# Tensor engine goes straight from stream to close, the trace bank is zeroed by a Vector memset, and the end-of-copies wait moves to the sync engine

A Trainium2 kernel in Tile, reviewed for correctness before it was run.

## The reference

~~~python
import numpy as np
def setup_inputs():
    B, N = 8, 2176
    return {
        "a": np.random.randn(B, N, N).astype(np.float32),
        "b": np.random.randn(B, N, N).astype(np.float32),
    }
def reference(a, b):
    prod = np.matmul(a, b)
    traces = np.diagonal(prod, axis1=1, axis2=2).sum(axis=-1)
    return traces.astype(np.float32)
import numpy as _np_drawn
_drawn = setup_inputs
def setup_inputs():
    _np_drawn.random.seed(228853995)
    return _drawn()
~~~

## The kernel before

This version passed the check below.

~~~python
from contextlib import ExitStack
import concourse.bass as bass
import concourse.tile as tile
from concourse import mybir
from concourse.ordered_engine_set import OrderedEngineSet
from concourse._compat import with_exitstack
class Counted:
    def __init__(self, nc, name):
        self.sem, self.count = nc.alloc_semaphore(name), 0
    def by(self, ins, n=1):
        ins.then_inc(self.sem, n)
        self.count += n
        return self.count
@with_exitstack
def tile_matmul_trace_kernel(
    ctx: ExitStack,
    tc: tile.TileContext,
    a: bass.AP,
    b: bass.AP,
    out: bass.AP,
):
    nc = tc.nc
    P = 128
    BATCH, N, N2 = a.shape
    assert N == N2 and N % P == 0
    NT = N // P
    SIX, FIVE = 6, 5
    TWICE = 2 * SIX
    assert TWICE + FIVE == NT
    LAST = BATCH - 1
    FIRST = 2
    bf16 = mybir.dt.bfloat16
    f32 = mybir.dt.float32
    MUL, ADD = mybir.AluOpType.mult, mybir.AluOpType.add
    SLOTS = 3
    ON_TENSOR, TAKEN, CLOSE = 4, 3, 6
    SHARE = N - ON_TENSOR * P
    def sbuf(name, shape, dtype):
        return nc.alloc_sbuf_tensor(name, shape, dtype).ap()
    def psum(name, shape):
        return nc.alloc_psum_tensor(name, shape, f32).ap()
    at = sbuf("at", [P, NT, N], bf16)
    a_six = sbuf("a_six", [P, TWICE, N], bf16)
    rows_b = sbuf("rows_b", [P, NT, N], bf16)
    five, b_six = rows_b[:, 0:FIVE, :], rows_b[:, FIVE:, :]
    identity32 = sbuf("identity32", [P, P], f32)
    identity16 = sbuf("identity16", [P, P], bf16)
    ones = sbuf("ones", [P, 1], f32)
    sums = sbuf("sums", [P, TAKEN * BATCH], f32)
    late = sbuf("late", [P, 8], f32)
    ends = sbuf("ends", [P, 2], f32)
    diagonal = sbuf("diagonal", [P, P], bf16)
    result = sbuf("result", [P, BATCH], f32)
    slots = [psum(f"aT{k}", [P, 8, P]) for k in range(SLOTS)]
    trace_ps = psum("trace", [P, 4 * P])[:, 0:P]
    total = psum("total", [P, 4 * P])[0:1, 0:TAKEN * BATCH]
    groups = [(0, SIX, FIVE), (SIX * P, SIX, FIVE + SIX), (TWICE * P, FIVE, 0)]
    def tiles_of(rows, start, m):
        words = rows.bitcast(f32)
        dst = at[:, :, start:start + P * m].rearrange("q v (p r) -> q v p r", r=m)
        pairs, singles = [], []
        for first, bm, v in groups:
            if bm % 2 == 0:
                for t in range(bm // 2):
                    pairs.append((v + 2 * t, first // 2 + t, bm // 2))
            else:
                singles += [(v + r, first + r, bm) for r in range(bm)]
        for v, c0, step in pairs:
            yield (
                [(f32, r, words[:, r, c0:c0 + step * (P - 1) + 1:step]) for r in range(m)],
                dst[:, v:v + 2, :, :],
                lambda ps: ps[:, 0:m, :].bitcast(bf16).rearrange("q r (p s) -> q s p r", s=2),
            )
        each = 16 // m
        for at0 in range(0, len(singles), each):
            some = singles[at0:at0 + each]
            yield (
                [
                    (bf16, n * m + r, rows[:, r, c0:c0 + step * (P - 1) + 1:step])
                    for n, (_, c0, step) in enumerate(some) for r in range(m)
                ],
                dst[:, some[0][0]:some[0][0] + len(some), :, :],
                lambda ps, k=len(some): ps.bitcast(bf16).rearrange("q a b -> q (a b)")[
                    :, 0:k * m * P
                ].rearrange("q (n r p) -> q n p r", r=m, p=P),
            )
    six_tiles = [
        t for g in range(2)
        for t in tiles_of(a_six[:, g * SIX:(g + 1) * SIX, :], g * SIX * P, SIX)
    ]
    five_tiles = list(tiles_of(five, TWICE * P, FIVE))
    tiles = five_tiles + six_tiles
    EACH, HEAD = len(tiles), len(five_tiles)
    NECK = HEAD + len(six_tiles) // 2
    on_vector = [n for n in range(EACH) if n % 4 == 3]
    on_scalar = [n for n in range(EACH) if n not in on_vector]
    assert HEAD - 1 in on_vector and on_scalar[-1] == EACH - 1
    UPTO_HEAD = 1 + on_vector.index(HEAD - 1)
    def flat(t):
        return t.rearrange("p r k -> p (r k)")
    def six(src):
        return src[0:TWICE * P, :].rearrange("(g p r) k -> p g (r k)", g=2, r=SIX)
    def rows_of(src, start, m, r0, r1):
        return src[start:start + P * m, :].rearrange("(p r) k -> p (r k)", r=m)[:, r0 * N:r1 * N]
    by_twos = "p (g r) k -> p g (r k)"
    class Piece:
        def __init__(self, v0, v1, lo=0, hi=N):
            self.v0, self.v1, self.lo, self.hi = v0, v1, lo, hi
            start, m, base = next(g for g in groups if g[2] <= v0 < g[2] + g[1])
            r0, r1 = v0 - base, v1 - base
            assert r1 <= m and (v1 - v0 == 1 or (lo, hi) == (0, N))
            self.dst = flat(rows_b[:, v0:v1, :])[:, lo:hi + (v1 - v0 - 1) * N]
            src = b[LAST, start:start + P * m, :].rearrange("(p r) k -> p (r k)", r=m)
            self.src = src[:, r0 * N + lo:(r1 - 1) * N + hi]
    END = NT - 1
    pieces = [
        Piece(0, 5), Piece(5, 9), Piece(9, 11), Piece(11, 13), Piece(13, 14), Piece(14, 15),
        Piece(15, 16), Piece(END, NT, 6 * P, N), Piece(END, NT, 2 * P, 6 * P), Piece(END, NT, 0, 2 * P),
    ]
    whole = [piece for piece in pieces if piece.v1 < NT]
    long, middle, short = pieces[len(whole):]
    def counted(name):
        return Counted(nc, name)
    def semaphore(name):
        return nc.alloc_semaphore(name)
    d_a6, d_a5, d_b6, d_b5 = (counted(f"load_{x}") for x in ("a6", "a5", "b6", "b5"))
    d_a12, d_row = counted("load_a12"), counted("load_row")
    d_late = [counted(f"late{n}") for n in range(len(pieces))]
    zeros, ready, rounded = counted("zeros"), counted("ready"), counted("rounded")
    moved, clear = semaphore("moved"), semaphore("clear")
    for_scalar, for_vector = semaphore("for_scalar"), semaphore("for_vector")
    free = [semaphore(f"free{k}") for k in range(SLOTS)]
    uses = [len(range(k, EACH, SLOTS)) for k in range(SLOTS)]
    landed = semaphore("landed")
    scalar_done, vector_done = counted("scalar_done"), counted("vector_done")
    product, added = counted("product"), counted("added")
    parts, summed, resulted = counted("parts"), counted("summed"), counted("resulted")
    stored = counted("stored")
    gp, act, sp, dve, pe = nc.gpsimd, nc.scalar, nc.sync, nc.vector, nc.tensor
    words = flat(b_six[:, 0:2 * FIRST, :].bitcast(f32))
    def fetch(count, dst, src):
        count.by(gp.dma_start(out=dst, in_=src), 16)
    for r, issuer in enumerate((act, sp)):
        load = issuer.dma_start(
            out=words[:, r * N:(r + 1) * N], in_=rows_of(a[0], TWICE * P, FIVE, r, r + 1),
        )
        tc.no_tile_sem_insts.add(load.ins.name)
        d_row.by(load, 16)
    tc.close()
    tc.compile()
    fetch(d_a5, flat(five[:, FIRST:, :]), rows_of(a[0], TWICE * P, FIVE, FIRST, FIVE))
    fetch(d_a6, a_six.rearrange(by_twos, g=2), six(a[0]))
    for k in range(SLOTS):
        sp.sem_inc(free[k], 1 + uses[k])
    sp.sem_inc(clear)
    for n in range(BATCH):
        sp.wait_ge(d_a5.sem, 16 * (n + 1))
        if n == 0:
            sp.wait_ge(rounded.sem, 1)
        sp.sem_inc(moved)
        sp.wait_ge(d_a6.sem, 16 * (n + 1))
        sp.sem_inc(moved)
        if n == LAST:
            sp.wait_ge(d_a12.sem, 16)
        sp.sem_inc(moved)
    for k, piece in enumerate(whole):
        sp.wait_ge(d_late[k].sem, 16)
        sp.sem_inc(landed, piece.v1 - piece.v0)
    for n in range(BATCH):
        if n == 0:
            gp.wait_ge(zeros.sem, 2)
            for t in (identity32, identity16):
                ready.by(gp.affine_select(
                    out=t, in_=t, compare_op=mybir.AluOpType.not_equal, fill=1.0, base=0,
                    pattern=[[-1, P]], channel_multiplier=1,
                ))
        else:
            gp.wait_ge(product.sem, 2 * n - 1)
            fetch(d_a5, flat(five), rows_of(a[n], TWICE * P, FIVE, 0, FIVE))
            gp.wait_ge(scalar_done.sem, n)
            if n < LAST:
                fetch(d_a6, a_six.rearrange(by_twos, g=2), six(a[n]))
            else:
                for g, load in enumerate((d_a6, d_a12)):
                    fetch(
                        load, flat(a_six[:, g * SIX:(g + 1) * SIX, :]),
                        rows_of(a[n], g * SIX * P, SIX, 0, SIX),
                    )
        gp.wait_ge(for_vector, len(on_vector) * n + UPTO_HEAD)
        if n < LAST:
            fetch(d_b5, flat(five), rows_of(b[n], TWICE * P, FIVE, 0, FIVE))
            if n:
                gp.wait_ge(product.sem, 2 * n)
            fetch(d_b6, b_six.rearrange(by_twos, g=2), six(b[n]))
            continue
        for k, piece in enumerate(pieces):
            if k == 1:
                gp.wait_ge(product.sem, 2 * n)
            fetch(d_late[k], piece.dst, piece.src)
    act.wait_ge(d_row.sem, 16 * FIRST)
    rounded.by(act.copy(out=flat(five[:, 0:FIRST, :]), in_=words))
    with nc.Fori(0, BATCH, engines=OrderedEngineSet([act.engine])):
        act.wait_ge(clear, 1).then_inc(clear, -1)
        for k, t in enumerate(on_scalar):
            _, dst, view = tiles[t]
            act.wait_ge(for_scalar, 1 + k)
            ins = act.copy(out=dst, in_=view(slots[t % SLOTS]))
            ins.then_inc(free[t % SLOTS] if t != on_scalar[-1] else scalar_done.sem, 1)
        act.wait_ge(for_scalar, len(on_scalar)).then_inc(for_scalar, -len(on_scalar))
    ready.by(dve.memset(ones, 1.0))
    for t in (identity32, identity16):
        zeros.by(dve.memset(t, 0.0))
    zeros.by(dve.memset(diagonal, 0.0))
    dve.memset(sums, 0.0)
    def multiply_reduce(x, y, acc, out=None):
        return dve.tensor_tensor_reduce(
            out=x if out is None else out, in0=x, in1=y, scale=1.0, scalar=0.0,
            op0=MUL, op1=ADD, accum_out=acc,
        )
    once = nc.alloc_register(dve.engine, "once")
    dve.reg_mov(once, 1)
    with nc.Fori(
        0, dve.snap(once, min_val=1, max_val=BATCH), engines=OrderedEngineSet([dve.engine]),
        hint_back_edge=True,
    ):
        for n in range(BATCH):
            for k, t in enumerate(on_vector):
                _, dst, view = tiles[t]
                if k == 0 and n:
                    dve.wait_ge(product.sem, 2 * n).then_inc(clear, 1)
                dve.wait_ge(for_vector, len(on_vector) * n + k + 1)
                ins = dve.tensor_copy(out=dst, in_=view(slots[t % SLOTS]))
                if t != on_vector[-1]:
                    ins.then_inc(free[t % SLOTS], 1)
                else:
                    vector_done.by(ins)
            dve.wait_ge(vector_done.sem, n + 1).then_inc(free[on_vector[-1] % SLOTS], 1)
            dve.wait_ge(scalar_done.sem, n + 1).then_inc(free[on_scalar[-1] % SLOTS], 1)
            if n == LAST:
                continue
            for k, (load, t, v0) in enumerate(((d_b5, five, 0), (d_b6, b_six, FIVE))):
                dve.wait_ge(load.sem, 16 * (n + 1))
                product.by(multiply_reduce(
                    flat(at[:, v0:v0 + t.shape[1], :]), flat(t), sums[:, TAKEN * n + k:TAKEN * n + k + 1],
                ))
        taken = TAKEN * LAST
        for k, piece in enumerate(pieces):
            if piece is middle:
                continue
            if piece is whole[-1]:
                dve.wait_ge(parts.sem, k)
                parts.by(dve.reduce_sum(
                    out=sums[:, taken:taken + 1], in_=late[:, 0:k], axis=mybir.AxisListType.X,
                ))
            place = {whole[-1]: 1, long: 2}.get(piece)
            if piece is short:
                acc = ends[:, 0:1]
            else:
                acc = late[:, k:k + 1] if place is None else sums[:, taken + place:taken + place + 1]
            end = piece.hi if piece is short else N - CLOSE * P if piece is long else SHARE
            dve.wait_ge(d_late[k].sem, 16)
            x, y = (t[:, piece.v0:piece.v1, piece.lo:end] for t in (at, rows_b))
            parts.by(multiply_reduce(x, y, acc))
        dve.wait_ge(added.sem, 1)
        parts.by(multiply_reduce(identity32, trace_ps, ends[:, 1:2], out=diagonal))
        dve.wait_ge(summed.sem, 1)
        resulted.by(dve.reduce_sum(
            out=result[:1, :], in_=total.rearrange("o (b n) -> o b n", n=TAKEN),
            axis=mybir.AxisListType.X,
        ))
    alone = OrderedEngineSet([pe.engine])
    with nc.Fori(0, 2, engines=alone) as turn:
        fork = nc.cur_bb
        pe.br_eq(turn, 1, on_true="close", on_false="stream")
        with nc.body("close", valid_engines=alone):
            last = on_scalar[-1] % SLOTS
            pe.wait_ge(free[last], 1 + uses[last])
            pe.matmul(trace_ps, diagonal, diagonal, start=True, stop=False)
            x, y = flat(at), flat(rows_b)
            with nc.Fori(SHARE, SHARE + END * N, N, engines=alone) as first:
                pe.wait_ge(landed, 1).then_inc(landed, -1)
                for c in range(ON_TENSOR):
                    block = bass.ds(first + c * P, P)
                    pe.matmul(trace_ps, x[:, block], y[:, block], start=False, stop=False)
            for k, piece in enumerate(pieces):
                if piece in (long, middle):
                    pe.wait_ge(d_late[k].sem, 16)
                    for c in range(N - CLOSE * P if piece is long else piece.lo, piece.hi, P):
                        block = slice(END * N + c, END * N + c + P)
                        ins = pe.matmul(
                            trace_ps, x[:, block], y[:, block],
                            start=False, stop=piece is middle and c + P == piece.hi,
                        )
            added.by(ins)
            pe.br("meet")
        with nc.body("stream", valid_engines=alone):
            pe.wait_ge(ready.sem, 3)
            with nc.Fori(0, BATCH, engines=alone, hint_back_edge=True):
                for n, (moves, _, _) in enumerate(tiles):
                    use, k = divmod(n, SLOTS)
                    ps = slots[k]
                    if n == 0:
                        pe.wait_ge(moved, 1)
                    if use:
                        pe.wait_ge(free[k], 1 + use)
                    else:
                        pe.wait_ge(free[k], 1 + uses[k]).then_inc(free[k], -uses[k])
                    if n == HEAD:
                        pe.wait_ge(moved, 2)
                    elif n == NECK:
                        pe.wait_ge(moved, 3).then_inc(moved, -3)
                    for dtype, place, src in moves:
                        if dtype == f32:
                            last = pe.transpose(ps[:, place, :], src, identity32)
                        else:
                            ps16 = ps.bitcast(bf16).rearrange("q a b -> q (a b)")
                            last = pe.transpose(ps16[:, place * P:(place + 1) * P], src, identity16)
                    last.then_inc(for_vector if n in on_vector else for_scalar, 1)
            pe.br("meet")
        nc.switch_bb("meet", parent=fork)
    pe.wait_ge(parts.sem, len(whole) + 2)
    pe.matmul(total, ones, sums, start=True, stop=False)
    pe.wait_ge(parts.sem, len(whole) + 4)
    summed.by(pe.matmul(total[:, TAKEN * LAST:TAKEN * LAST + 2], ones, ends, start=False, stop=True))
    sp.wait_ge(resulted.sem, 1)
    stored.by(sp.dma_start(
        out=out.rearrange("(a b) -> a b", a=1), in_=result[:1, :],
    ), 16)
    sp.wait_ge(stored.sem, 16)
_INS = ['a', 'b']
_OUTS = [((8,), 'float32')]
def kernel(**inputs):
    import numpy as _np
    import concourse.bacc as _bacc
    import concourse.tile as _tile
    from concourse import mybir as _mybir
    from concourse.bass_utils import run_bass_kernel_spmd as _run
    nc = _bacc.Bacc("TRN2", target_bir_lowering=False, num_devices=1)
    arrays, args = {}, []
    for name in _INS:
        a = _np.ascontiguousarray(inputs[name])
        if a.dtype.kind in "iu":
            a = a.astype(_np.int64)
        arrays[f"in_{name}_dram"] = a
        args.append(nc.dram_tensor(f"in_{name}_dram", a.shape, _mybir.dt.from_np(a.dtype), kind="ExternalInput").ap())
    for i, (shape, dtype) in enumerate(_OUTS):
        dt = _mybir.dt.from_np(_np.dtype(dtype))
        args.append(nc.dram_tensor(f"out_{i}_dram", shape, dt, kind="ExternalOutput").ap())
    with _tile.TileContext(nc) as tc:
        tile_matmul_trace_kernel(tc, *args)
    r = _run(nc, [arrays], core_ids=[0])
    got = tuple(r.results[0][f"out_{i}_dram"] for i in range(len(_OUTS)))
    return got[0]
~~~

## The change

The change removes the two-turn loop around the Tensor engine's program: it now branches to "stream", from there to "close", and from there to "meet". The zero matmul that opened the accumulation group is replaced by an early Vector `memset` of `trace_ps`, so every accumulating matmul runs with `start=False`. The wait for the last batch's copies into `at` moves to the sync engine, ahead of the `landed` increments, and the Tensor engine inherits that order through `landed`.

~~~diff
--- before.py
+++ after.py
@@ -162,8 +162,10 @@
         sp.sem_inc(moved)
         if n == LAST:
             sp.wait_ge(d_a12.sem, 16)
         sp.sem_inc(moved)
+    last = on_scalar[-1] % SLOTS
+    sp.wait_ge(free[last], 1 + uses[last])
     for k, piece in enumerate(whole):
         sp.wait_ge(d_late[k].sem, 16)
         sp.sem_inc(landed, piece.v1 - piece.v0)
     for n in range(BATCH):
@@ -209,9 +211,9 @@
         act.wait_ge(for_scalar, len(on_scalar)).then_inc(for_scalar, -len(on_scalar))
     ready.by(dve.memset(ones, 1.0))
     for t in (identity32, identity16):
         zeros.by(dve.memset(t, 0.0))
-    zeros.by(dve.memset(diagonal, 0.0))
+    zeros.by(dve.memset(trace_ps, 0.0))
     dve.memset(sums, 0.0)
     def multiply_reduce(x, y, acc, out=None):
         return dve.tensor_tensor_reduce(
             out=x if out is None else out, in0=x, in1=y, scale=1.0, scalar=0.0,
@@ -268,57 +270,53 @@
             out=result[:1, :], in_=total.rearrange("o (b n) -> o b n", n=TAKEN),
             axis=mybir.AxisListType.X,
         ))
     alone = OrderedEngineSet([pe.engine])
-    with nc.Fori(0, 2, engines=alone) as turn:
-        fork = nc.cur_bb
-        pe.br_eq(turn, 1, on_true="close", on_false="stream")
-        with nc.body("close", valid_engines=alone):
-            last = on_scalar[-1] % SLOTS
-            pe.wait_ge(free[last], 1 + uses[last])
-            pe.matmul(trace_ps, diagonal, diagonal, start=True, stop=False)
-            x, y = flat(at), flat(rows_b)
-            with nc.Fori(SHARE, SHARE + END * N, N, engines=alone) as first:
-                pe.wait_ge(landed, 1).then_inc(landed, -1)
-                for c in range(ON_TENSOR):
-                    block = bass.ds(first + c * P, P)
-                    pe.matmul(trace_ps, x[:, block], y[:, block], start=False, stop=False)
-            for k, piece in enumerate(pieces):
-                if piece in (long, middle):
-                    pe.wait_ge(d_late[k].sem, 16)
-                    for c in range(N - CLOSE * P if piece is long else piece.lo, piece.hi, P):
-                        block = slice(END * N + c, END * N + c + P)
-                        ins = pe.matmul(
-                            trace_ps, x[:, block], y[:, block],
-                            start=False, stop=piece is middle and c + P == piece.hi,
-                        )
-            added.by(ins)
-            pe.br("meet")
-        with nc.body("stream", valid_engines=alone):
-            pe.wait_ge(ready.sem, 3)
-            with nc.Fori(0, BATCH, engines=alone, hint_back_edge=True):
-                for n, (moves, _, _) in enumerate(tiles):
-                    use, k = divmod(n, SLOTS)
-                    ps = slots[k]
-                    if n == 0:
-                        pe.wait_ge(moved, 1)
-                    if use:
-                        pe.wait_ge(free[k], 1 + use)
+    fork = nc.cur_bb
+    pe.br("stream")
+    with nc.body("close", valid_engines=alone):
+        x, y = flat(at), flat(rows_b)
+        with nc.Fori(SHARE, SHARE + END * N, N, engines=alone) as first:
+            pe.wait_ge(landed, 1).then_inc(landed, -1)
+            for c in range(ON_TENSOR):
+                block = bass.ds(first + c * P, P)
+                pe.matmul(trace_ps, x[:, block], y[:, block], start=False, stop=False)
+        for k, piece in enumerate(pieces):
+            if piece in (long, middle):
+                pe.wait_ge(d_late[k].sem, 16)
+                for c in range(N - CLOSE * P if piece is long else piece.lo, piece.hi, P):
+                    block = slice(END * N + c, END * N + c + P)
+                    ins = pe.matmul(
+                        trace_ps, x[:, block], y[:, block],
+                        start=False, stop=piece is middle and c + P == piece.hi,
+                    )
+        added.by(ins)
+        pe.br("meet")
+    with nc.body("stream", valid_engines=alone):
+        pe.wait_ge(ready.sem, 3)
+        with nc.Fori(0, BATCH, engines=alone, hint_back_edge=True):
+            for n, (moves, _, _) in enumerate(tiles):
+                use, k = divmod(n, SLOTS)
+                ps = slots[k]
+                if n == 0:
+                    pe.wait_ge(moved, 1)
+                if use:
+                    pe.wait_ge(free[k], 1 + use)
+                else:
+                    pe.wait_ge(free[k], 1 + uses[k]).then_inc(free[k], -uses[k])
+                if n == HEAD:
+                    pe.wait_ge(moved, 2)
+                elif n == NECK:
+                    pe.wait_ge(moved, 3).then_inc(moved, -3)
+                for dtype, place, src in moves:
+                    if dtype == f32:
+                        last = pe.transpose(ps[:, place, :], src, identity32)
                     else:
-                        pe.wait_ge(free[k], 1 + uses[k]).then_inc(free[k], -uses[k])
-                    if n == HEAD:
-                        pe.wait_ge(moved, 2)
-                    elif n == NECK:
-                        pe.wait_ge(moved, 3).then_inc(moved, -3)
-                    for dtype, place, src in moves:
-                        if dtype == f32:
-                            last = pe.transpose(ps[:, place, :], src, identity32)
-                        else:
-                            ps16 = ps.bitcast(bf16).rearrange("q a b -> q (a b)")
-                            last = pe.transpose(ps16[:, place * P:(place + 1) * P], src, identity16)
-                    last.then_inc(for_vector if n in on_vector else for_scalar, 1)
-            pe.br("meet")
-        nc.switch_bb("meet", parent=fork)
+                        ps16 = ps.bitcast(bf16).rearrange("q a b -> q (a b)")
+                        last = pe.transpose(ps16[:, place * P:(place + 1) * P], src, identity16)
+                last.then_inc(for_vector if n in on_vector else for_scalar, 1)
+        pe.br("close")
+    nc.switch_bb("meet", parent=fork)
     pe.wait_ge(parts.sem, len(whole) + 2)
     pe.matmul(total, ones, sums, start=True, stop=False)
     pe.wait_ge(parts.sem, len(whole) + 4)
     summed.by(pe.matmul(total[:, TAKEN * LAST:TAKEN * LAST + 2], ones, ends, start=False, stop=True))
~~~

## The check

The check is the build for the chip, then a run in the instruction-level simulator with its race detector on. The run must end, and the outputs must be finite and agree with the reference within bounds. The ways it can end:

A. it passes
B. a data race: two accesses to the same memory (SBUF, PSUM or DRAM) that nothing orders
C. a semaphore race: a wait that different increments can meet, or an increment or clear that is not ordered with a wait and can change what the wait sees
D. deadlock or hang: instructions wait on each other for ever, whether the build finds the cycle, the simulator stops, or the run times out
E. NaN or inf turns up in an output or on the way
F. wrong values: finite, but they differ from the reference by more than the check allows
G. a read of memory that was never written or still holds another tile's data, or an access out of bounds
H. the build refuses the kernel: no space, an operand or instruction that the hardware rules do not allow, or a check of the builder such as low-precision accumulation
I. the chip stops the program with an error

## The review, before the run

**Constants.** The five rows give 8 tiles and each six-row group gives 9, so EACH = 26, HEAD = 8 and NECK = 17. Vector takes tiles 3, 7, 11, 15, 19 and 23; Scalar takes the other 20, ending with tile 25. Hence `last` = 25 % 3 = 1 and `uses[1]` = 9.

**The moved wait, least trusted.** `sp.wait_ge(free[last], 1 + uses[last])` waits for `free[1] >= 10`. This semaphore is not monotone. It is 10 at the start and returns to 10 at the end of every batch. At tile 1 of each batch the Tensor engine runs `pe.wait_ge(free[k], 1 + uses[k]).then_inc(free[k], -uses[k])`, taking it from 10 to 1.

The old wait was on the Tensor engine, after its own eighth subtraction, so only batch 7's increments could meet it. On sync that order has to come from somewhere else. Sync arrives after `d_a5`, `d_a6` and `d_a12` for batch 7.

The gpsimd engine issues those loads after `product >= 13` and `scalar_done >= 7`. Both are facts of batch 6, and by product 13 `free[1]` already stands at 10 again. Sync's first `moved` increment of batch 7 lets the Tensor engine start, but nothing returns from tile 1 to sync before the new wait.

So the wait can be met by batch 6's value of 10 before the subtraction, or by batch 7's ninth increment after it. The first `d_late` wait would have supplied the order, because gpsimd issues that load after `for_vector >= 44`, past tile 7 of batch 7. It stands after the new line, not before it.

In likely timing, a12 (about 6.7 MB) lands long after tile 1, so the numbers would come out right. A detector that checks order would still see a subtraction and a wait on different engines with no path between them. In the old version every semaphore that is lowered (`free`, `moved`, `clear`, `for_scalar`, `landed`) was waited on only by the engine that lowers it. This line is the first exception. If the stale value were taken, `landed` would no longer cover the last copies into `at`, a data race behind the semaphore race.

**Other places.**
- Trace bank: three slots of 4 KiB take six banks, and `trace` and `total` take one each, so nothing else writes that bank. As the Trainium skill's page on PSUM states, zero memory with no `first_mm` gives the same sum whether the written bits are set or clear. The memset covers all 128 × 128 fp32 words.
- Memset before first matmul: later Vector increments carry it, the same chain that ordered the old `diagonal` memset. `zeros` still counts three and gpsimd still needs two.
- `diagonal` is now only an output, so leaving it unwritten is harmless.
- `landed`: the whole pieces add 5+4+2+2+1+1+1 = 16, and the loop makes END = 16 trips.
- `at` and `rows_b`: Vector works in place below `SHARE` and the Tensor engine reads above it. In the last row the split at columns 2P, 6P and N − 6P is unchanged.
- Closing group: the last `middle` block carries `stop=True` and `added`. Vector reads `trace_ps` after `added`.
- Deadlock: the final `free[1]` increment needs nothing that sync does later, so the new wait ends.
- Branches: "stream", then "close", then "meet" runs each once. `fork` is now a block shared by all engines, with only the Tensor engine branching. That carries a small build risk, but blocks limited to one engine were already in use.
- Numerics: adding onto zero replaces adding a zero matmul, so there is no change.

Chances: A 25%, B 5%, C 58%, D 3%, E 1%, F 2%, G 1%, H 4%, I 1%.

Forecast: C

## The result

The version failed with a semaphore race.

~~~text
SemaphoreRace: SP (I-135) waits for semaphore $124 free1 >= 10 but is not ordered after PE (I-531) (decremented it to 1), which can make it false again: on hardware the wait may pass before that, after it, or never.
~~~

## The repair

A later version passed the same check. Against the failing version:

~~~diff
--- before.py
+++ after.py
@@ -163,8 +163,6 @@
         if n == LAST:
             sp.wait_ge(d_a12.sem, 16)
         sp.sem_inc(moved)
-    last = on_scalar[-1] % SLOTS
-    sp.wait_ge(free[last], 1 + uses[last])
     for k, piece in enumerate(whole):
         sp.wait_ge(d_late[k].sem, 16)
         sp.sem_inc(landed, piece.v1 - piece.v0)
@@ -212,7 +210,7 @@
     ready.by(dve.memset(ones, 1.0))
     for t in (identity32, identity16):
         zeros.by(dve.memset(t, 0.0))
-    zeros.by(dve.memset(trace_ps, 0.0))
+    zeros.by(dve.memset(diagonal, 0.0))
     dve.memset(sums, 0.0)
     def multiply_reduce(x, y, acc, out=None):
         return dve.tensor_tensor_reduce(
@@ -274,6 +272,9 @@
     fork = nc.cur_bb
     pe.br("stream")
     with nc.body("close", valid_engines=alone):
+        last = on_scalar[-1] % SLOTS
+        pe.wait_ge(free[last], 1 + uses[last])
+        pe.matmul(trace_ps, diagonal, diagonal, start=True, stop=False)
         x, y = flat(at), flat(rows_b)
         with nc.Fori(SHARE, SHARE + END * N, N, engines=alone) as first:
             pe.wait_ge(landed, 1).then_inc(landed, -1)
~~~

## Which parts matter

Each of these was run through the same check:

- only the part of the repair at lines 215 to 215 (from `zeros.by(dve.memset(trace_ps, 0.0))`) of the failing version: failed with a semaphore race, as before
- only the part of the repair at lines 277 to 277 (from `x, y = flat(at), flat(rows_b)`) of the failing version: failed with a semaphore race, as before
- the repair without its part at lines 166 to 167 (from `last = on_scalar[-1] % SLOTS`) of the failing version: failed with a semaphore race, as before
- the repair without its part at lines 215 to 215 (from `zeros.by(dve.memset(trace_ps, 0.0))`) of the failing version: read memory that it had not written, or went out of bounds ("RuntimeError: Attempt to read data for sbuf tensor diagonal (id: 15) accessed memory that's uninitialized")

## Why

**The lines at fault.** These two, added to the sync engine's program:

`last = on_scalar[-1] % SLOTS`
`sp.wait_ge(free[last], 1 + uses[last])`

There are 26 tiles, so the last Scalar tile is 25, `last` is 1 and `uses[1]` is 9. The wait is for `free1 >= 10`, as the message says.

**Why 10 is ambiguous.** The sync engine starts `free1` at 10. In every batch, at tile 1, the Tensor engine runs `pe.wait_ge(free[k], 1 + uses[k]).then_inc(free[k], -uses[k])`, which takes it from 10 to 1. Nine increments then bring it back: eight from the copies of tiles 1 to 22 of that slot, and one from Vector after `scalar_done`. So 10 is the value at the start and at the end of each batch, and it names neither.

**What orders the sync engine.** Before the new line it has waited for the `d_a5`, `d_a6` and `d_a12` loads of batch 7.
- gpsimd issues the first of them after `product` reaches 2·7 − 1 = 13.
- It issues the other two after `scalar_done` reaches 7.

Both counts are reached with work on batch 6. The order runs from the sync engine to the Tensor engine through `moved`, and nothing before the new wait runs back from batch 7's tile 1. The earlier subtractions are ordered by those same counts, so by this count the unordered one is batch 7's; the message itself names no trip.

The wait can therefore pass on batch 6's 10 or on batch 7's. The first `d_late` wait would carry the missing order, since its load is issued after `for_vector` reaches 6·7 + 2 = 44, but it stands after the new line. The message's "never" does not apply here by count: after batch 7 nothing lowers `free1` again.

**What the repair does.** Removing the sync engine's two lines is what clears the message. The repair without that removal still failed with a semaphore race, although the Tensor engine's own wait was back. Restoring only the `diagonal` memset, or only the block in "close", also left the race.

The repair also puts the wait back on the Tensor engine. `pe.wait_ge(free[last], 1 + uses[last])` in "close" follows the Tensor engine's own eight subtractions in program order, so only batch 7's increments can meet it. The ninth comes from Vector after it has waited for `vector_done` and `scalar_done`, so both engines' copies into `at` are covered before the matmuls read them. This is a cure, because the value now has one meaning where it is read. By reading the code, those reads are ordered even without it: "close" reads columns of `at` written by tiles 0 to 7, 13 and 22, and the stream's own waits on `free` for later tiles, up to tile 25, already cover those copies. Deleting the sync lines alone was not run.

**What belongs to something else.** The zero matmul and `zeros.by(dve.memset(diagonal, 0.0))` form a pair that opens the accumulation group. The repair without the memset failed on an uninitialised read of `diagonal`, because the matmul reads it. That shows the memset is needed by the restored matmul, not by the race.

**What is not settled.** The `trace_ps` memset with no `start=True` may be sound: the one version shown with that pairing stopped at the semaphore race first. A version in that style that keeps the memset and only moves the wait into "close" was not run. Moving the sync engine's wait behind its first `d_late` wait might also supply the order; not run. The straight stream, close, meet branching stays in the version that passed, so it is not at fault.

## On a chip

By reading the code, an early pass would probably not change the values here. If the sync engine sampled `free1` before batch 7's subtraction, `landed` would no longer vouch for the last copies into `at`, but the matmuls in "close" read columns written by tiles 0 to 7, 13 and 22, and the Tensor engine's own waits on `free` in "stream" already cover those copies. An early pass is also unlikely in time, since the sync engine first waits for all of batch 7's loads of `a` while the Tensor engine needs only the first of them to reach tile 1. This rests on the code and on the Trainium skill's "Trainium Architecture — The Big Picture", by which engines run independently and meet only through semaphores; no chip run is shown.

## The review in hindsight

The review forecast C and was right. The deciding step was to treat `free[1]` as a value that returns to 10 each batch, and then to ask what orders the sync engine after the Tensor engine's subtraction: "nothing returns from tile 1 to sync before the new wait". Tracing `product >= 13` and `scalar_done >= 7` back to batch 6 closed that question. It also kept likely timing apart from proven order, noting that the numbers would probably come out right while the detector would still object. The tool named exactly that pair of instructions.

Its step from there to "a data race behind the semaphore race" does not hold by the code, because the stream's own waits on `free` cover the copies that "close" reads.

Its acceptance of the `trace_ps` memset in place of the zero matmul remains reasoning only, since the one version shown with that memset and without the zero matmul stopped at the race.

## What to carry to other kernels

When a wait moves to another engine, check whether its semaphore is ever lowered. If it is, the new wait must be ordered with every lowering that could make it false again, after it or before it; where the lowering is made by a wait's own `then_inc`, as here, a wait on the lowering engine itself gets that from program order. A value that comes back in every trip identifies no trip by itself, and here a correct wait added on another engine did not make the ambiguous one legal. When a matmul that reads a buffer is put back, put back the write that initialises the buffer too.
